# A change to a kernel

A Trainium2 kernel in Tile. Each change is traced through the code before it is run; then its result is given, and at the end why.

## The inputs

From the reference program:

~~~python
D_MODEL = 1024
BATCH = 1
SEQ = 1024
DEPTH = 1
N_META = 16
CHUNK = 128
RET_HEADS = 4
RET_DK = 128
RET_DV = 128
DSA_HEADS = 8
DSA_DH = 64
IDX_HEADS = 8
IDX_DH = 64
TOPK_MAX = 256
D_FF = 4 * D_MODEL
N_BUCKETS = 32
MAX_DISTANCE = 128
ROPE_BASE = 10000.0
EPS = 1e-6
NEG = -1e30
RET_W = RET_HEADS * RET_DV
DSA_W = DSA_HEADS * DSA_DH
D_MIX = RET_W + DSA_W
COL_SIZES = (RET_HEADS * RET_DK, RET_HEADS * RET_DK, RET_W, RET_W,
             DSA_W, DSA_DH, DSA_DH, IDX_HEADS * IDX_DH, IDX_DH, IDX_HEADS)
D_IN = sum(COL_SIZES)
SPLIT_POINTS = tuple(int(v) for v in np.cumsum(COL_SIZES)[:-1])
kernel_name = "hymba_retention_dsa_hybrid"
_drawn_inputs = setup_inputs
def setup_inputs(seed: int = 0) -> dict:
    key = jax.random.key(seed)
    ks = jax.random.split(key, 12)
    f32 = jnp.float32
    nrm = lambda k, s: jax.random.normal(k, s, dtype=f32)
    return {
        "x": nrm(ks[0], (BATCH, SEQ, D_MODEL)),
        "meta_tokens": nrm(ks[1], (N_META, D_MODEL)),
        "norm1_w": 1.0 + 0.02 * nrm(ks[2], (DEPTH, D_MODEL)),
        "w_in": nrm(ks[3], (DEPTH, D_MODEL, D_IN)) * D_MODEL ** -0.5,
        "ret_norm_w": 1.0 + 0.02 * nrm(ks[4], (DEPTH, RET_W)),
        "q_norm_w": 1.0 + 0.02 * nrm(ks[5], (DEPTH, DSA_DH)),
        "k_norm_w": 1.0 + 0.02 * nrm(ks[6], (DEPTH, DSA_DH)),
        "rel_bias": 0.5 * nrm(ks[7], (N_BUCKETS, DSA_HEADS)),
        "w_out": nrm(ks[8], (DEPTH, D_MIX, D_MODEL)) * D_MIX ** -0.5,
        "norm2_w": 1.0 + 0.02 * nrm(ks[9], (DEPTH, D_MODEL)),
        "w_ff1": nrm(ks[10], (DEPTH, D_MODEL, D_FF)) * D_MODEL ** -0.5,
        "w_ff2": nrm(ks[11], (DEPTH, D_FF, D_MODEL)) * D_FF ** -0.5,
    }
def setup_inputs(seed=0):
    import zlib
    import numpy as np
    out = dict(_drawn_inputs(seed))
    spreads = {}
    factors = {'norm1_w': 2.797, 'ret_norm_w': 6.895, 'q_norm_w': 8.0, 'k_norm_w': 8.0, 'norm2_w': 3.298}
    for name, (base, spread) in spreads.items():
        noise = np.random.default_rng([zlib.crc32(name.encode()), seed]).standard_normal(out[name].shape)
        drawn = base * np.exp(spread * noise) if base else spread * noise
        out[name] = __import__('jax').numpy.asarray(drawn.astype(out[name].dtype))
    for name, factor in factors.items():
        out[name] = (out[name] * factor).astype(out[name].dtype)
    return out
~~~

## The kernel

This version passes the check below. Parts that the changes do not touch are left out, as marked.

~~~python
from contextlib import ExitStack
import numpy as np
import concourse.bass as bass
import concourse.tile as tile
from concourse import mybir
from concourse._compat import with_exitstack
F32 = mybir.dt.float32
F32R = mybir.dt.float32r
BF = mybir.dt.bfloat16
I32 = mybir.dt.int32
AF = mybir.ActivationFunctionType
ALU = mybir.AluOpType
PSUM = bass.MemoryType.PSUM
DRAM = bass.MemoryType.DRAM
D = 1024
T = 1024
NM = 16
NB = 8
NK = NM + T
KW = 1088
FF = 4096
NF = FF // 128
EPS = 1e-6
BIG = 1e30
TOPK = 256
RQ, RK, RV, RG, DQ, DK, DV, IQ, IK, IW = 0, 512, 1024, 1536, 2048, 2560, 2624, 2688, 3200, 3264
WIN = 240
WB = 9
SCRATCH = 1024
def shape_constants():
# ... lines 31 to 35 left out
    for b in range(9):
        a = ang[NM + 128 * b:NM + 128 * b + 128] if b < 8 else ang[:NM]
        cos[:len(a), b] = np.cos(a)
        sin[:len(a), b] = np.sin(a)
    lg = np.log(1.0 - 2.0 ** (-5.0 - np.arange(4)))
    i = np.arange(128)
# ... lines 42 to 44 left out
    for h in range(4):
        dec[:, h] = np.exp(-lg[h] * 128.0) * (i[None, :] >= i[:, None])
        vec[:, 0, h] = np.exp(lg[h] * (i + 1.0))
        vec[:, 1, h] = np.exp(lg[h] * (127.0 - i)) * sc
        vec[:NM, 2, h] = np.exp(lg[h] * (15.0 - i[:NM])) * sc
    gam = [float(np.exp(lg[h] * 128)) for h in range(4)]
    L = WIN + 127
# ... lines 52 to 60 left out
    return ident, np.ascontiguousarray(pack), hot, gam
def chunks(n, c0=0):
    k = -(-n // 512)
    out = []
    for j in range(k):
        a, b = (n * j // k) // 64 * 64, (n * (j + 1) // k) // 64 * 64 if j + 1 < k else n
        out.append((c0 + a, b - a))
    return out
@with_exitstack
def layer(ctx, tc, x, meta, norm1_w, w_in, ret_w, q_w, k_w, rel, w_out, norm2_w, w1, w2,
          ident_d, pack_d, hot_d, out, gam):
    nc = tc.nc
    const = ctx.enter_context(tc.tile_pool(name="const", bufs=1))
    wp = ctx.enter_context(tc.tile_pool(name="wp", bufs=1))
    small = ctx.enter_context(tc.tile_pool(name="small", bufs=2))
    pg = ctx.enter_context(tc.tile_pool(name="pg", bufs=1))
    keep = ExitStack()
    kp_ = keep.enter_context(tc.tile_pool(name="keep", bufs=1, side="right"))
    idx = ExitStack()
    px = idx.enter_context(tc.tile_pool(name="px", bufs=1, side="right"))
    stage = ExitStack()
    big = stage.enter_context(tc.tile_pool(name="p1", bufs=1))
    pp = ctx.enter_context(tc.tile_pool(name="pp", bufs=2, space=PSUM))
    dr = ctx.enter_context(tc.tile_pool(name="dr", bufs=1, space=DRAM))
    def psA():
        return pp.tile([128, 512], F32, tag="A", name="psA", bufs=3)
    def psB():
        return pp.tile([128, 512], F32, tag="R", name="psB", bufs=5)
    p2 = {}
    def page(shape, dt, name):
        return pg.tile(shape, dt, tag="pg", name=name, bufs=8)
    def page_b(shape, dt, name):
        return p2["p"].tile(shape, dt, tag="pgb", name=name, bufs=4)
    def u_page(name):
        return page([128, 4, 512], F32R, name)
    def row(name, shape=(128, D)):
        return big.tile(list(shape), F32, tag="row", name=name, bufs=3)
    def bcast(src, n):
        return bass.AP(tensor=src.tensor, offset=src.offset, ap=[[0, 128], [1, n]])
    def shift(pool, n):
        nc.gpsimd.memset(pool.tile([128, n // 4], F32, name="shift", bufs=1), 0.0)
    shift(const, 128)
    shift(small, 224)
    ident = const.tile([128, 128], F32, name="ident")
    nc.sync.dma_start(ident, ident_d)
    nrow = const.tile([128, D], F32, name="nrow", tag="nrow")
    nc.sync.dma_start(nrow, bcast(norm1_w, D))
    nhalf = const.tile([128, 9], F32, name="nhalf")
    nc.vector.memset(nhalf, -0.5)
    epst = {}
    for f in (1.0, 4.0, 64.0):
        epst[f] = const.tile([128, 9], F32, name=f"eps{int(f)}")
        nc.vector.memset(epst[f], EPS * f)
    def rsqrt(ms, k, f=1.0, P=128):
        y = small.tile([128, k], F32, name="rs_y", tag=f"rsy{k}", bufs=1 if k == 9 else 6)
        nc.gpsimd.tensor_tensor(y[:P], ms, epst[f][:P, :k], op=ALU.add)
        nc.gpsimd.tensor_tensor(y[:P], y[:P], nhalf[:P, :k], op=ALU.pow)
        return y
    def norm_T(src, P, dst, u=None):
        ss = small.tile([128, 1], F32, name="ss")
        if u is None:
            u = row("u")
        nc.scalar.activation(u[:P, :D], src, AF.Square, scale=D ** -0.5, accum_out=ss[:P])
        r = rsqrt(ss[:P], 1, 1.0, P)
        nc.vector.scalar_tensor_tensor(u[:P, :D], src, r[:P], nrow[:P], op0=ALU.mult, op1=ALU.mult)
        for dg in range(2):
            tp = psB().rearrange("p (a b) -> p a b", a=4)
            for a in range(4):
                d = 4 * dg + a
                nc.tensor.transpose(tp[:, a, :P], u[:P, 128 * d:128 * d + 128], ident[:P, :P])
            hi, lo = dst(dg)
            nc.scalar.activation(hi, tp[:, :, :P], AF.Copy)
            nc.vector.tensor_tensor(lo, tp[:, :, :P], hi.bitcast(F32), op=ALU.subtract)
    ikh = px.tile([128, KW], F32R, name="ikh")
    ikl = px.tile([128, KW], F32R, name="ikl")
    xin = {}
    for b in (1, 2):
        xin[b] = px.tile([128, D], F32, tag="iq", name="xt", bufs=2)
    uth, utl = [], []
    for t in range(2):
        uth.append([u_page(f"uh{t}{g}") for g in range(2)])
        utl.append([u_page(f"ul{t}{g}") for g in range(2)])
    jk = big.tile([128, 128], BF, name="jk")
    jk_top = big.tile([128, NK], BF, name="jk_top")
    jk_cnt = big.tile([128, NM + 768], BF, name="jk_cnt")
    umh = const.tile([128, 8, NM], F32R, name="umh")
    uml = const.tile([128, 8, NM], F32R, name="uml")
    def load_x(b):
        xt = xin.get(b)
        if xt is None:
            xt = row("xt")
        nc.sync.dma_start(xt[:, :D], x[128 * b:128 * b + 128, :])
        return xt
    altc = [0]
    def split(raw, n, alt=False):
        hi, lo = [wp.tile([128, n], F32R, tag=f"w{k}", name=f"w{k}", bufs=WB) for k in "hl"]
        shp = hi if len(raw.shape) == 2 else hi.rearrange("p (a b) -> p a b", a=raw.shape[1])
        shl = lo if len(raw.shape) == 2 else lo.rearrange("p (a b) -> p a b", a=raw.shape[1])
        nc.scalar.activation(shp, raw, AF.Copy)
        if alt:
            altc[0] += 1
        (nc.vector if alt and altc[0] % 2 else nc.gpsimd).tensor_tensor(shl, raw, shp.bitcast(F32), op=ALU.subtract)
        return hi, lo
    def load_cols(src, slices, d0=0, nd=8, alt=False):
        n = sum(w for _, w in slices)
        hs, ls = [], []
        for d in range(d0, d0 + nd, 2):
            raw = wp.tile([128, 2, n], F32, tag="wr", name="wr", bufs=3)
            w = slices[0][1]
            step = slices[1][0] - slices[0][0] if len(slices) > 1 else 0
            if len(slices) > 2:
                for j in range(2):
                    a = bass.AP(tensor=src.tensor, offset=src[128 * (d + j):, slices[0][0]:].offset,
                                ap=[[src.shape[1], 128], [step, len(slices)], [1, w]])
                    nc.sync.dma_start(raw[:, j].rearrange("p (s w) -> p s w", w=w), a)
            else:
                c = 0
                for s, w in slices:
                    nc.sync.dma_start(raw[:, :, c:c + w],
                                      src[128 * d:128 * d + 256, s:s + w].rearrange("(j p) w -> p j w", p=128))
                    c += w
            for j in range(2):
                h, l = split(raw[:, j], n, alt)
                hs.append(h)
                ls.append(l)
        return hs, ls
    def u_sl(b, d):
        if b == 8:
            return umh[:, d, :], uml[:, d, :]
        o = 128 * (b % 4)
        return uth[b // 4][d // 4][:, d % 4, o:o + 128], utl[b // 4][d // 4][:, d % 4, o:o + 128]
    def proj(ps, b, hs, ls, c0, n):
        P = NM if b == 8 else 128
        for d in range(8):
            uh, ul = u_sl(b, d)
            wh, wl = hs[d][:, c0:c0 + n], ls[d][:, c0:c0 + n]
            nc.tensor.matmul(ps[:P, :n], uh, wh, start=d == 0, stop=False)
            nc.tensor.matmul(ps[:P, :n], ul, wh, start=False, stop=False)
            nc.tensor.matmul(ps[:P, :n], uh, wl, start=False, stop=d == 7)
    def do_norm1(b):
        if b == 8:
            xm = row("xt")
            nc.sync.dma_start(xm[:NM, :D], meta)
            norm_T(xm[:NM, :D], NM, lambda g: (umh[:, 4 * g:4 * g + 4, :], uml[:, 4 * g:4 * g + 4, :]))
        else:
            o = 128 * (b % 4)
            xt = load_x(b)
            norm_T(xt[:, :D], 128, lambda g: (uth[b // 4][g][:, :, o:o + 128], utl[b // 4][g][:, :, o:o + 128]))
    NS = 200
    kn = big.tile([128, 9, 64], F32, name="kn")
    vv = kp_.tile([128, 9, 128], F32R, name="vv")
    absw = const.tile([128, NB, 8], F32, name="absw")
    sgnw = const.tile([128, NB, 8], F32, name="sgnw")
    w8 = const.tile([128, NB, 8], F32, name="w8")
    kss = const.tile([128, 9], F32, name="kss")
    nc.vector.memset(kss, 1.0)
    def small_proj(b, hs, ls):
        P = NM if b == 8 else 128
        ps = psA()
        proj(ps, b, hs, ls, 0, NS)
        s = big.tile([128, NS], F32, name="smp", tag="fg", bufs=2)
        nc.scalar.activation(s[:P], ps[:P, :NS], AF.Copy)
        jk64 = jk[:, :64]
        nc.scalar.activation(jk64[:P], s[:P, 72:136], AF.Square, scale=0.125, accum_out=kss[:P, b:b + 1])
        nc.vector.tensor_copy(kn[:P, b], s[:P, 72:136])
        nc.scalar.activation(vv[:P, b, 0:64], s[:P, 136:200], AF.Copy)
        nc.vector.tensor_tensor(vv[:P, b, 64:128], s[:P, 136:200], vv[:P, b, 0:64].bitcast(F32), op=ALU.subtract)
        if b < 8:
            nc.vector.tensor_scalar(w8[:, b], s[:, 64:72], 8.0 ** -0.5, None, op0=ALU.mult)
            nc.vector.scalar_tensor_tensor(absw[:, b], w8[:, b], -1.0, w8[:, b], op0=ALU.mult, op1=ALU.max)
            nc.scalar.activation(sgnw[:, b], w8[:, b], AF.Sign)
        return s
    def stacks(tp, n, k0, hi, lo, sign):
        k = slice(k0, k0 + n)
        for a in (slice(0, 64), slice(64, 128)):
            nc.scalar.activation(hi[a, k], tp[0:64, :n], AF.Copy, scale=sign)
        for a in (slice(0, 64), slice(64, 128)):
            nc.vector.scalar_tensor_tensor(lo[a, k], tp[0:64, :n], sign, hi[0:64, k].bitcast(F32),
                                           op0=ALU.mult, op1=ALU.subtract)
    def key_T(srcs, k0, hi, lo, sign=1.0):
        tp = psB()
        n = 0
        for s, P in srcs:
            nc.tensor.transpose(tp[0:64, n:n + P], s, ident[:P, :P])
            n += P
        stacks(tp, n, k0, hi, lo, sign)
    ncol = [NM + 128 * (i + 1) for i in range(NB)]
    sc = [None] * NB
    def sc_tile(i, shape, dt, name):
        return kp_.tile(shape, dt, tag=f"sc{i}", name=name)
    def load_small():
        sh, sl = [], []
        lo8 = big.tile([128, 1728], F32R, tag="pk", name="wsl")[:, :8 * NS].rearrange("p (a b) -> p a b", a=8)
        for g in range(4):
            raw = wp.tile([128, 2, NS], F32, tag="wr", name="wrs", bufs=3)
            for c, w0, w in ((0, IK, 72), (72, DK, 128)):
                nc.sync.dma_start(raw[:, :, c:c + w], w_in[256 * g:256 * g + 256, w0:w0 + w].rearrange("(j p) w -> p j w", p=128))
            for j in range(2):
                hi = big.tile([128, NS], F32R, tag=("t1", "t2", "ro", "qkT")[g], name="wsh", bufs=2)
                lo = lo8[:, 2 * g + j]
                nc.scalar.activation(hi, raw[:, j], AF.Copy)
                (nc.vector if j else nc.gpsimd).tensor_tensor(lo, raw[:, j], hi.bitcast(F32), op=ALU.subtract)
                sh.append(hi)
                sl.append(lo)
        return sh, sl
    def index_q(b):
        ps = psA()
        proj(ps, b, ih, il, 0, 512)
        nat = wp.tile([128, 512], F32, tag="rl", name="nat", bufs=2)
        nc.scalar.activation(nat, ps, AF.Copy, scale=0.125)
        tp = psB()
        for c in range(4):
            nc.tensor.transpose(tp[:, 128 * c:128 * c + 128], nat[:, 128 * c:128 * c + 128], ident)
        st = px.tile([128, 8, 128], F32R, tag="iq", name="iq", bufs=2)
        t4 = tp.rearrange("p (c n) -> p c n", c=4)
        q4 = st.rearrange("p (c e) n -> p c e n", e=2)
        for e in range(2):
            a, z = (slice(0, 64), slice(64, 128)) if e == 0 else (slice(64, 128), slice(0, 64))
            nc.scalar.activation(q4[a, :, e], t4[a], AF.Copy)
            nc.vector.tensor_tensor(q4[z, :, e], t4[a], q4[a, :, e].bitcast(F32), op=ALU.subtract)
        return st
    def index(i, st):
        sc[i] = sc_tile(i, [128, ncol[i]], F32, "sc")
        for h in range(8):
            for c0, w in chunks(ncol[i]):
                dst = sc[i][:, c0:c0 + w]
                ps = psB()
                nc.tensor.matmul(ps[:, :w], st[:, h], ikh[:, c0:c0 + w], start=True, stop=False)
                nc.tensor.matmul(ps[:, :w], st[:, h], ikl[:, c0:c0 + w], start=False, stop=True)
                r = big.tile([128, 512], F32, tag="oh", name="rl", bufs=3)
                nc.scalar.activation(r[:, :w], ps[:, :w], AF.Relu, scale=absw[:, i, h:h + 1])
                if h == 0:
                    nc.vector.tensor_scalar(dst, r[:, :w], sgnw[:, i, h:h + 1], None, op0=ALU.mult)
                else:
                    nc.vector.scalar_tensor_tensor(dst, r[:, :w], sgnw[:, i, h:h + 1], dst, op0=ALU.mult, op1=ALU.add)
        diag = sc[i][:, ncol[i] - 128:]
        nc.gpsimd.affine_select(diag, diag, pattern=[[-1, 128]], compare_op=ALU.is_ge, fill=-BIG,
                                base=0, channel_multiplier=1)
    do_norm1(0)
    L = hot_d.shape[1]
    hot = wp.tile([32, L], F32, tag="rl", name="hot", bufs=2)
    nc.sync.dma_start(hot, hot_d)
    relt = const.tile([32, 8], F32, name="relt")
    nc.sync.dma_start(relt, rel)
    g1 = dr.tile([8, L], F32, name="g1")
    gd = dr.tile([128, 8, L], F32, name="gd")
    ps = psA()
    nc.tensor.matmul(ps[:8, :L], relt, hot, start=True, stop=True)
    gt = wp.tile([8, L], F32, tag="rl", name="gt", bufs=2)
    nc.scalar.activation(gt, ps[:8, :L], AF.Copy)
    nc.sync.dma_start(g1, gt)
    g1a = g1[:]
# ... lines 313 to 315 left out
    do_norm1(8)
    ih, il = load_cols(w_in, [(IQ, 512)], alt=True)
    for b in range(NB):
        if b + 2 < NB:
            do_norm1(b + 2)
        sb = small_proj(b, sh, sl)
        key_T([(sb[:, 0:64], 128)], NM + 128 * b, ikh, ikl)
        if b == 0:
            s8 = small_proj(8, sh, sl)
            key_T([(s8[:NM, 0:64], NM)], 0, ikh, ikl)
        if b:
            index(b, index_q(b))
    idx.close()
    sc[0] = sc_tile(0, [128, ncol[0]], F32, "sc")
    nc.gpsimd.memset(sc[0], 0.0)
    nc.gpsimd.affine_select(sc[0][:, NM:], sc[0][:, NM:], pattern=[[-1, 128]], compare_op=ALU.is_ge, fill=BIG,
                            base=0, channel_multiplier=1)
    shift(kp_, 224)
    pk = big.tile([128, 1728], F32, name="pk", tag="pk")
    nc.sync.dma_start(pk[:, :pack_d.shape[1]], pack_d)
    cosT = pk[:, 0:576].rearrange("p (b c) -> p b c", b=9)
    sinT = pk[:, 576:1152].rearrange("p (b c) -> p b c", b=9)
    decT = pk[:, 1152:1664].rearrange("p (h c) -> p h c", h=4)
    vecs = pk[:, 1664:1676].rearrange("p (k h) -> p k h", k=3)
    kgain = const.tile([128, 64], F32, name="kgain")
    nc.sync.dma_start(kgain, bcast(k_w, 64))
    qgain = const.tile([128, 64], F32, name="qgain")
    nc.sync.dma_start(qgain, bcast(q_w, 64))
    shift(const, 288)
    rgain = big.tile([128, 512], F32, name="rgain")
    nc.sync.dma_start(rgain, bcast(ret_w, 512))
    att = ExitStack()
    ap_ = att.enter_context(tc.tile_pool(name="att", bufs=1, side="right"))
    knh = ap_.tile([128, KW], F32R, name="knh")
    knl = ap_.tile([128, KW], F32R, name="knl")
    bias = ap_.tile([128, 8, WIN], F32, name="bias")
    kr = rsqrt(kss, 9)
    for b in range(9):
        P = NM if b == 8 else 128
        nc.vector.scalar_tensor_tensor(kn[:P, b], kn[:P, b], kr[:P, b:b + 1], kgain[:P], op0=ALU.mult, op1=ALU.mult)
    key_T([(kn[:NM, 8], NM)], 0, knh, knl, -1.0)
    for t in range(2):
        key_T([(kn[:, b], 128) for b in range(4 * t, 4 * t + 4)], NM + 512 * t, knh, knl, -1.0)
    gap = gd[:]
    nc.sync.dma_start(bias, bass.AP(tensor=gap.tensor, offset=gap.offset + 127, ap=[[8 * L - 1, 128], [L, 8], [1, WIN]]))
    yrd = dr.tile([128, NB, 512], F32, name="yrd")
    qd = dr.tile([128, NB, 512], F32, name="qd")
    def rotate(ps, P, b, nqk, name):
        src = ps[:P, 0:128 * nqk].rearrange("p (q s c) -> p q s c", q=nqk, s=2)
        t1 = big.tile([128, 2, 2, 64], F32, name="t1", tag="t1", bufs=2)
        t2 = big.tile([128, 2, 2, 64], F32, name="t2", tag="t2", bufs=2)
        nc.vector.tensor_tensor(t1[:P, :nqk], src, cosT[:P, b, None, None, :].to_broadcast([P, nqk, 2, 64]), op=ALU.mult)
        nc.vector.tensor_tensor(t2[:P, :nqk], src, sinT[:P, b, None, None, :].to_broadcast([P, nqk, 2, 64]), op=ALU.mult)
        ro = big.tile([128, 2, 2, 64], F32, name="ro", tag="ro", bufs=2)
        nc.gpsimd.tensor_tensor(ro[:P, :nqk, 0], t1[:P, :nqk, 0], t2[:P, :nqk, 1], op=ALU.subtract)
        nc.gpsimd.tensor_tensor(ro[:P, :nqk, 1], t1[:P, :nqk, 1], t2[:P, :nqk, 0], op=ALU.add)
        return ro.rearrange("p q s c -> p q (s c)")
    st = {}
    def ret_meta(h):
        hs, ls = st["w", h]
        ps = psA()
        proj(ps, 8, hs, ls, 128, 256)
        km = rotate(ps, NM, 8, 1, "km")
        vm = big.tile([128, 128], F32, name="vm", tag="vz", bufs=2)
        nc.scalar.activation(vm[:NM], ps[:NM, 128:256], AF.Copy, scale=vecs[:NM, 2, h:h + 1])
        pd = psB()
        nc.tensor.matmul(pd[:, 0:128], km[:NM, 0], vm[:NM], start=True, stop=True)
        S = big.tile([128, 128], F32, name="S", tag="S", bufs=2)
        nc.scalar.activation(S, pd[:, 0:128], AF.Copy)
        st["S", h] = S
    def ret_in(h, c):
        hs, ls = st["w", h]
        q = c % 4
        if q == 0:
            st["ss", h] = small.tile([128, 4], F32, name="ssr")
            st["oh", h] = big.tile([128, 4, 128], F32, name="oh", tag="oh", bufs=3)
            st["fg", h] = big.tile([128, 4, 128], F32, name="fg", tag="fg", bufs=2)
        ps = psA()
        proj(ps, c, hs, ls, 0, 512)
        ro = rotate(ps, 128, c, 2, "ro")
        vz = big.tile([128, 128], F32, name="vz", tag="vz", bufs=2)
        nc.scalar.activation(vz, ps[:, 256:384], AF.Copy, scale=vecs[:, 1, h:h + 1])
        th = big.tile([128, 128], F32, name="th", tag="th", bufs=2)
        nc.scalar.activation(th, ps[:, 384:512], AF.Tanh, scale=0.5)
        gs = big.tile([128, 128], F32, name="gs", tag="gs", bufs=2)
        nc.vector.tensor_tensor(gs, ps[:, 384:512], rgain[:, 128 * h:128 * h + 128], op=ALU.mult)
        nc.vector.scalar_tensor_tensor(st["fg", h][:, q], th, 1.0, gs, op0=ALU.add, op1=ALU.mult)
        return h, c, ro, vz, st["ss", h], st["oh", h], st["fg", h]
    def ret_out(h, c, ro, vz, ssr, oh, fg):
        q = c % 4
        S = st["S", h]
        tp = psB()
        nc.tensor.transpose(tp[:, 0:128], ro[:, 0], ident)
        nc.tensor.transpose(tp[:, 128:256], ro[:, 1], ident)
        qkT = big.tile([128, 256], F32, name="qkT", tag="qkT", bufs=2)
        nc.scalar.activation(qkT, tp[:, 0:256], AF.Copy)
        p1 = psB()
        nc.tensor.matmul(p1[:, 0:128], qkT[:, 128:256], qkT[:, 0:128], start=True, stop=True)
        if c < 7:
            nc.tensor.matmul(p1[:, 128:256], ro[:, 1], vz, start=True, stop=True)
        sm = big.tile([128, 128], F32, name="sm", tag="sm", bufs=2)
        nc.vector.tensor_tensor(sm, p1[:, 0:128], decT[:, h], op=ALU.mult)
        p2 = psB()
        nc.tensor.matmul(p2[:, 0:128], qkT[:, 0:128], S, start=True, stop=False)
        nc.tensor.matmul(p2[:, 0:128], sm, vz, start=False, stop=True)
        if c < 7:
            Sn = big.tile([128, 128], F32, name="S", tag="S", bufs=2)
            nc.vector.scalar_tensor_tensor(Sn, S, gam[h], p1[:, 128:256], op0=ALU.mult, op1=ALU.add)
            st["S", h] = Sn
        nc.scalar.activation(oh[:, q], p2[:, 0:128], AF.Copy, scale=vecs[:, 0, h:h + 1])
        nc.scalar.activation(jk, oh[:, q], AF.Square, scale=2.0 * 128.0 ** -0.5, accum_out=ssr[:, q:q + 1])
        if q == 3:
            r = rsqrt(ssr, 4, 4.0)
            for j in range(4):
                nc.vector.scalar_tensor_tensor(oh[:, j], oh[:, j], r[:, j:j + 1], fg[:, j], op0=ALU.mult, op1=ALU.mult)
            nc.sync.dma_start(yrd[:, c - 3:c + 1, 128 * h:128 * h + 128], oh)
    hs, ls = load_cols(w_in, [(DQ, 512)], alt=True)
    for b in range(NB):
        ps = psA()
        proj(ps, b, hs, ls, 0, 512)
        p3 = ps.rearrange("p (h c) -> p h c", h=8)
        sq = big.tile([128, 8, 64], F32, tag="fg", name="sq", bufs=2)
        qn = wp.tile([128, 8, 64], F32, tag="rl", name="qn", bufs=2)
        nc.scalar.activation(qn, p3, AF.Copy)
        nc.scalar.activation(sq, qn, AF.Square)
        ssq = small.tile([128, 8], F32, name="ssq")
        nc.vector.tensor_reduce(ssq, sq, axis=mybir.AxisListType.X, op=ALU.add)
        r = rsqrt(ssq, 8, 64.0)
        nc.vector.tensor_tensor(qn, qn, r[:, :, None].to_broadcast([128, 8, 64]), op=ALU.mult)
# ... lines 445 to 454 left out
    at = {}
    kc = [0]
    def open_att():
        at["q"] = page([128, 2, 8, 128], F32R, "qs")
        at["m"] = page([128, 2, 4, WIN], F32, "mb")
    def load_q(i):
        qr = wp.tile([128, 512], F32, tag="rl", name="qr", bufs=2)
        nc.sync.dma_start(qr, qd[:, i])
        tp = psA()
        for c in range(4):
            nc.tensor.transpose(tp[:, 128 * c:128 * c + 128], qr[:, 128 * c:128 * c + 128], ident)
        qst[i] = at["q"][:, i % 2]
        t4 = tp.rearrange("p (c n) -> p c n", c=4)
        q4 = qst[i].rearrange("p (c e) n -> p c e n", e=2)
        for e in range(2):
            a, z = (slice(0, 64), slice(64, 128)) if e == 0 else (slice(64, 128), slice(0, 64))
            nc.scalar.activation(q4[a, :, e], t4[a], AF.Copy)
            nc.vector.tensor_tensor(q4[z, :, e], t4[a], q4[a, :, e].bitcast(F32), op=ALU.subtract)
    def attend_p(i, g):
        n = ncol[i]
        win = wins[i]
        mb = at["m"][:, g]
        u = 2 * i + g
        nc.gpsimd.tensor_tensor(mb[:, :, :win], bias[:, 4 * g:4 * g + 4, WIN - win:],
                                sc[i][:, None, n - win:].to_broadcast([128, 4, win]), op=ALU.add)
        P = []
        sums = small.tile([128, 4], F32, name="sums")
        rs = small.tile([128, 4], F32, name="rs")
        for hh in range(4):
# ... lines 484 to 487 left out
            mn = small.tile([128, len(segs[i])], F32, name="mn", tag=f"mn{len(segs[i])}")
            for k, (c0, w, last) in enumerate(segs[i]):
                ps = psA()
                nc.tensor.matmul(ps[:, :w], qst[i][:, 4 * g + hh, :], knh[:, c0:c0 + w], start=True, stop=False)
                nc.tensor.matmul(ps[:, :w], qst[i][:, 4 * g + hh, :], knl[:, c0:c0 + w], start=False, stop=True)
                nc.vector.tensor_tensor_reduce(
                    out=p[:, c0:c0 + w], in0=ps[:, :w], in1=mb[:, hh, :win] if last else sc[i][:, c0:c0 + w],
                    scale=1.0, scalar=3e38, op0=ALU.add, op1=ALU.min, accum_out=mn[:, k:k + 1])
            m1 = mn
            if len(segs[i]) > 1:
                m1 = small.tile([128, 1], F32, name="m1")
                nc.vector.tensor_reduce(m1, mn, axis=mybir.AxisListType.X, op=ALU.min)
            nc.scalar.activation(p[:, :n], p[:, :n], AF.Exp, scale=-1.0, bias=m1, accum_out=sums[:, hh:hh + 1])
            P.append(p)
            yield
# ... lines 503 to 505 left out
    def attend_v(i, g):
        P, rs = res.pop((i, g))
        if g == 0:
            ydsa[i] = p2["p"].tile([128, 4, 128], F32, tag="yd", name="yd", bufs=4) if i else ap_.tile([128, 4, 128], F32, name="yd0")
        y = ydsa[i]
        pv = psB()
        tiles = [(8, 0, NM)] + [(b, NM + 128 * b, 128) for b in range(i + 1)]
        for k, (b, k0, kp) in enumerate(tiles):
            tp = psB()
            for hh in range(4):
                nc.tensor.transpose(tp[:kp, 128 * hh:128 * hh + 128], P[hh][:, k0:k0 + kp], ident)
            if "h" not in at:
                at["h"] = [page([128, 4, 512], F32R, "ph")]
            kc[0] += 1
            e = kc[0] % 2
            ph, pl = at["h"][e // 2][:, e % 2], at["h"][e // 2][:, 2 + e % 2]
            nc.scalar.activation(ph[:kp], tp[:kp], AF.Copy)
            nc.vector.tensor_tensor(pl[:kp], tp[:kp], ph[:kp].bitcast(F32), op=ALU.subtract)
            nc.tensor.matmul(pv, vv[:kp, b, :], ph[:kp], start=k == 0, stop=False)
            nc.tensor.matmul(pv, vv[:kp, b, :], pl[:kp], start=False, stop=k == len(tiles) - 1)
            yield
        rb = psB()
        for hh in range(4):
            nc.tensor.transpose(rb[:, 128 * hh:128 * hh + 128], rs[:, hh:hh + 1].to_broadcast([128, 128]), ident)
        r4 = rb.rearrange("p (c e n) -> p c e n", c=2, e=2)
        p4 = pv.rearrange("p (c e n) -> p c e n", c=2, e=2)
        tmp = small.tile([128, 2, 128], F32, name="ytmp", tag="ytmp", bufs=1)
        for e in range(2):
            a, z = (slice(0, 64), slice(64, 128)) if e == 0 else (slice(64, 128), slice(0, 64))
            nc.scalar.activation(tmp[a], p4[z, :, e], AF.Copy)
            nc.vector.tensor_tensor(tmp[a], p4[a, :, e], tmp[a], op=ALU.add)
            nc.vector.tensor_tensor(y[a, 2 * g:2 * g + 2], r4[a, :, e], tmp[a], op=ALU.mult)
    nrow = const.tile([128, D], F32, name="nrow2", tag="nrow")
    nc.sync.dma_start(nrow, bcast(norm2_w, D))
    hd = dr.tile([128, NB, D], F32, name="hd")
# ... lines 541 to 543 left out
    def out_prep(ch, b):
        yr = wp.tile([128, 512], F32, tag="rl", name="yr", bufs=2)
        nc.sync.dma_start(yr, yrd[:, b])
        if "y" not in at:
            at["y"] = [[p2["p"].tile([128, 512], F32R, tag="aop", name="ys", bufs=6) for _ in range(4)],
                       page([128, 4, 512], F32R, "ys")]
            at["y"][1] = [at["y"][1][:, k] for k in range(4)]
            at["hp"] = [p2["p"].tile([128, 512], F32, tag="aop", name="hp", bufs=6) for _ in range(2)]
        oc[0] += 1
        hp = at["hp"][oc[0] % 2]
        nc.sync.dma_start(hp, x[128 * b:128 * b + 128, 512 * ch:512 * ch + 512])
        tp = psB()
        for c in range(4):
            nc.tensor.transpose(tp[:, 128 * c:128 * c + 128], yr[:, 128 * c:128 * c + 128], ident)
        ys = [a.rearrange("p (c n) -> p c n", c=4) for a in at["y"][oc[0] % 2]]
        for k, src in enumerate((tp.rearrange("p (c n) -> p c n", c=4), ydsa[b])):
            nc.scalar.activation(ys[k], src, AF.Copy)
            (nc.gpsimd if k else nc.vector).tensor_tensor(ys[2 + k], src, ys[k].bitcast(F32), op=ALU.subtract)
        return ys, hp
    def out_w(ch, alt=False):
        ow[0] = load_cols(w_out, [(512 * ch, 512)], alt=alt)
    def out_mm(ch, b, ys, hp):
        hs, ls = ow[0]
        ps = psB()
        for d in range(8):
            yh, yl = ys[d // 4][:, d % 4], ys[2 + d // 4][:, d % 4]
            nc.tensor.matmul(ps, yh, hs[d], start=d == 0, stop=False)
            nc.tensor.matmul(ps, yl, hs[d], start=False, stop=False)
            nc.tensor.matmul(ps, yh, ls[d], start=False, stop=d == 7)
            yield
        dst = hrow[0][:, b % 2, :512] if b >= 4 and ch == 0 else hp
        nc.vector.tensor_tensor(dst, ps, hp, op=ALU.add)
        nc.sync.dma_start(hd[:, b, 512 * ch:512 * ch + 512], dst)
    def out_piece(ch, b):
        if b == 0:
            out_w(ch, ch == 0)
        pre = out_prep(ch, b)
        yield
        yield from out_mm(ch, b, *pre)
    def spread(*gens):
        live = [[0.5 / n, n, g] for n, g in gens]
        while live:
            e = min(live, key=lambda v: v[0])
            try:
                next(e[2])
                e[0] += 1.0 / e[1]
            except StopIteration:
                live.remove(e)
# ... lines 592 to 609 left out
    def count_ge(g, cand, cnt, jk_):
        for j, i in enumerate(g):
            nc.vector.tensor_scalar(jk_[:, :ncol[i]], sc[i], cand[:, j:j + 1], 0.0, op0=ALU.is_ge, op1=ALU.add,
                                    accum_out=cnt[:, j:j + 1])
    def count_sign(g, cand, cnt):
        for j, i in enumerate(g):
            nc.scalar.activation(jk_top[:, :ncol[i]], sc[i], AF.Sign, scale=-1.0, bias=cand[:, j:j + 1],
                                 accum_out=cnt[:, j:j + 1])
    def topk(g, on_act):
        k = len(g)
        def st(name, dt, bufs=2):
            return small.tile([128, k], dt, name=name, tag=f"{name}{g[0]}", bufs=bufs)
# ... lines 622 to 629 left out
        if on_act:
            nc.vector.tensor_scalar(step, t0, 2.0, 1.0, op0=ALU.mult, op1=ALU.add)
        cand = st("tcand", I32)
        nc.vector.tensor_scalar(cand, t0, 1 << 30, None, op0=ALU.bitwise_xor)
# ... lines 634 to 651 left out
        if on_act:
            up1 = st("tcand", I32)
            nc.gpsimd.tensor_tensor(up1, cand, step, op=ALU.add)
            cnt = st("tcnt", F32)
            count_ge(g, up1.bitcast(F32), cnt, jk_)
            tt = st("tt", I32)
            nc.vector.scalar_tensor_tensor(tt, cnt, TOPK - 0.5, step, op0=ALU.is_ge, op1=ALU.mult)
            fin = st("tfin", I32, 1)
            nc.gpsimd.tensor_tensor(fin, cand, tt, op=ALU.add)
            cand = fin
        thr = cand.bitcast(F32)
        for j, i in enumerate(g):
            n = ncol[i]
            Tj = thr[:, j:j + 1]
            need = small.tile([128, 1], F32, name="need")
            nc.vector.tensor_scalar(jk_[:, :n], sc[i], Tj, 0.0, op0=ALU.is_gt, op1=ALU.add, accum_out=need)
            nc.vector.tensor_scalar(need, need, -1.0, float(TOPK), op0=ALU.mult, op1=ALU.add)
            eq = big.tile([128, NK], BF, tag="eq", name="eq", bufs=1)
            nc.vector.tensor_scalar(eq[:, :n], sc[i], Tj, None, op0=ALU.is_equal)
            cum = row("cum", (128, NK))
            nc.vector.tensor_tensor_scan(cum[:, :n], eq[:, :n], eq[:, :n], 0.0, op0=ALU.add, op1=ALU.max)
            nc.vector.scalar_tensor_tensor(eq[:, :n], cum[:, :n], need, eq[:, :n], op0=ALU.is_le, op1=ALU.mult)
            nc.vector.scalar_tensor_tensor(eq[:, :n], sc[i], Tj, eq[:, :n], op0=ALU.is_gt, op1=ALU.add)
            nc.vector.tensor_scalar(sc[i], eq[:, :n], -BIG, BIG, op0=ALU.mult, op1=ALU.add)
            diag = sc[i][:, n - 128:]
            nc.gpsimd.affine_select(diag, diag, pattern=[[-1, 128]], compare_op=ALU.is_ge, fill=BIG,
                                    base=0, channel_multiplier=1)
    runs = [topk([2, 3, 4, 5], False), topk([1, 6, 7], True)]
    while runs:
        for g in list(runs):
            try:
                next(g)
            except StopIteration:
                runs.remove(g)
    stage.close()
    p2["p"] = ctx.enter_context(tc.tile_pool(name="p2", bufs=1))
    pieces = {4: [(0, 0)], 5: [(0, 1)], 7: [(0, 2)], 9: [(0, 3)], 10: [(1, 0)], 11: [(1, 1)], 12: [(1, 2)],
              13: [(1, 3)], 14: [(1, 4)], 15: [(1, 5)]}
    for u in range(2, 2 * NB):
        i, g = u // 2, u % 2
        if g == 0 and i + 1 < NB:
            load_q(i + 1)
        work = [(4, attend_p(i, g))]
        if u == 2:
            work.append((2, attend_v(0, 0)))
        work.append(((u - 1) // 2 + 2, attend_v((u - 1) // 2, (u - 1) % 2)))
# ... lines 698 to 700 left out
    G = 2
    NP = NF // G
    ADD, SUB = ALU.add, ALU.subtract
    U = {m: [page_b([128, 4, 512], F32R, f"u{m}{k}") for k in "hl"] for m in (2, 4)}
    f1 = [page([128, 4, 4, 128], F32, "f1") for _ in range(2)]
    def norm2(b, src, u):
        ss = small.tile([128, 1], F32, name="ss")
        nc.scalar.activation(u, src, AF.Square, scale=D ** -0.5, accum_out=ss)
        r = rsqrt(ss, 1)
        nc.vector.scalar_tensor_tensor(u, src, r, nrow, op0=ALU.mult, op1=ALU.mult)
# ... lines 711 to 719 left out
        def halves(m, x, eng):
            h, l = [v[:, :, s] for v in U[m]]
            nc.scalar.activation(h, x, AF.Copy)
            eng.tensor_tensor(l, x, h.bitcast(F32), op=SUB)
        def temp():
            if b < 4:
                return wp.tile([128, 4, 128], F32, tag="wr", name="ut", bufs=3)
            return p2["p"].tile([128, 4, 128], F32, tag="yd", name="ut", bufs=4)
        def total(m, x, y, op, eng):
            t = temp()
            nc.vector.tensor_tensor(t, x, y, op=op)
            halves(m, t, eng)
        g1, g2 = f1[0][:, b % 4], f1[1][:, b % 4]
        if b < 4:
            nc.scalar.activation(g1, tps[0], AF.Copy)
            halves(2, tps[0], nc.vector)
            nc.scalar.activation(g2, tps[1], AF.Copy)
            total(4, tps[1], g1, SUB, nc.gpsimd)
        else:
            t = temp()
            nc.scalar.activation(t, tps[0], AF.Copy)
            total(3, t, tps[1], SUB, nc.gpsimd)
            halves(5, tps[1], nc.vector)
            total(6, tps[0], g1, ADD, nc.gpsimd)
            total(7, tps[1], g2, ADD, nc.vector)
            nc.vector.tensor_tensor(g1, tps[1], g1, op=ADD)
    def norms_a():
        nr = [page([128, 2, D], F32, "nr") for _ in range(2)]
        for b in range(4):
            nc.sync.dma_start(nr[b % 2][:, 0], hd[:, b])
            yield from norm2(b, nr[b % 2][:, 0], nr[b % 2][:, 1])
            yield
# ... lines 752 to 754 left out
    big = ctx.enter_context(tc.tile_pool(name="p3", bufs=1, side="right"))
    def page_c(shape, dt, name):
        return big.tile(shape, dt, tag="pgc", name=name, bufs=5)
    hrow.append(page_c([128, 2, D], F32, "hrow"))
    shift(big, 224)
    def load_h(b):
        nc.sync.dma_start(hrow[0][:, b % 2, 512:], hd[:, b, 512:])
    for m, pg_ in ((5, page), (3, page), (6, page_c), (7, page_c)):
        U[m] = [pg_([128, 4, 512], F32R, f"u{m}{k}") for k in "hl"]
    def norm2_b(b):
        if b == 4:
            hrow.append(page([128, 2, D], F32, "un"))
        yield from norm2(b, hrow[0][:, b % 2], hrow[1][:, b % 2])
        if b < 6:
            load_h(b + 2)
    W1 = {2: ("b1", "b2", ADD), 4: ("b2",), 3: ("a1",), 5: ("a1", "a2", ADD), 6: ("b1", "a1", SUB), 7: ("a2", "b2", SUB),
          1: ("a1", "b2", ADD)}
    EVAC = {2: [("1b", 1), ("2b", -1)], 4: [("1b", "+"), ("1a", 1)], 3: [("2a", 1), ("2b", "+")], 5: [("2a", "+"), ("1a", "-")],
            6: [("2b", "+")], 7: [("1a", "+")], 1: [("1a", "+"), ("2b", "+")]}
    FIN = {("1b", 4), ("2a", 5), ("1a", 1), ("2b", 1)}
    ORD = (2, 4, 3, 5, 6, 7, 1)
    groups = [(1, ORD[:2]), (0, ORD), (1, ORD[2:])] + [(p, ORD) for p in range(2, NP)]
    units = [(gi, p, m) for gi, (p, ms) in enumerate(groups) for m in ms]
    hid = {m: dr.tile([128, NP, 512], F32, name=f"hid{m}") for m in ORD}
    HELD = {"1a": 1, "1b": 2, "2b": 4}
    raws = {}
    def w1_load(gi, dg):
        if gi >= len(groups):
            return
        p = groups[gi][0]
        raw = wp.tile([128, 4, 128 * G], F32, tag="wr", name="wr1", bufs=3)
        nc.sync.dma_start(raw, w1[512 * dg:512 * dg + 512, 128 * G * p:128 * G * (p + 1)].rearrange("(a p) f -> p a f", p=128))
        raws[gi, dg] = raw
    def operand(srcs, op, tot=None):
        hi, lo = [wp.tile([128, 512], F32R, tag=f"w{k}", name=f"w{k}", bufs=WB) for k in "hl"]
        s = srcs[0]
        view = (lambda v: v) if len(s.shape) == 2 else (lambda v: v.rearrange("p (a b) -> p a b", a=s.shape[1]))
        if len(srcs) == 2:
            s = view(wp.tile([128, 512], F32, tag="rl", name="sum", bufs=2))
            nc.vector.tensor_tensor(s, *srcs, op=op)
            if tot is not None:
                tot.append(s)
        nc.scalar.activation(view(hi), s, AF.Copy)
        nc.vector.tensor_tensor(view(lo), s, view(hi).bitcast(F32), op=SUB)
        return hi, lo
    wops = {}
    def prep1(n):
        if n >= len(units):
            return
        gi, p, m = units[n]
        if n == 0 or units[n - 1][0] != gi:
            w1_load(gi + 1, 0)
        spec = W1[m]
        srcs = [raws[gi, int(k[1]) - 1][:, :, 128 * "ab".index(k[0]):128 * "ab".index(k[0]) + 128] for k in spec[:2]]
        wops[n] = operand(srcs, spec[2] if len(spec) > 2 else None)
        if n + 1 == len(units) or units[n + 1][0] != gi:
            w1_load(gi + 1, 1)
    C = {}
    AHEAD1 = 4
    def unit1(n):
# ... lines 815 to 817 left out
        ps = psA() if n % 2 else psB()
# ... lines 819 to 824 left out
        for q, how in EVAC[m]:
            if how in (1, -1):
                tag, k = ("yd", 4) if q in ("1a", "2b") else ("aop", 6)
                C[p, q] = p2["p"].tile([128, 512], F32, tag=tag, name="c" + q, bufs=k)
# ... lines 829 to 843 left out
    NO = 4
    NQ = NP // NO
    NS_ = 7
    grp = {}
    ORD2 = (1, 5, 6, 3, 7, 2, 4)
    BOP = {1: ("a1",), 5: ("a2", "a1", SUB), 6: ("a2",), 3: ("b2",), 7: ("a2", "a1", SUB), 2: ("b1",),
           4: ("b1", "a2", SUB)}
    DST = {1: (2,), 5: (5,), 6: (3,), 3: (3,), 7: (5,), 2: (2,), 4: (4,)}
    CONT = {6: 1, 7: 6, 4: 7, 3: 5}
    def behind(t, ap):
        if ap is not None:
            nc.gpsimd.tensor_copy(t[:, 0, 0:1], ap[:, 0:1].bitcast(F32))
    def load_a(k, after=None):
        if k >= NQ * NS_:
            return
        o, m = k // NS_, ORD2[k % NS_]
        grp[o, m] = page_b([128, NO, 512], F32, f"ga{m}")
        behind(grp[o, m], after)
        nc.sync.dma_start(grp[o, m], hid[m][:, NO * o:NO * o + NO])
    def load_b(o, q, after=None):
        if o >= NQ:
            return
        grp[o, q] = (page if q[0] == "a" else page_c)([128, NO, 512], F32, "g" + q)
        behind(grp[o, q], after)
        c0 = 512 * (int(q[1]) - 1)
        r0 = 128 * G * NO * o
        nc.sync.dma_start(grp[o, q], w2[r0:r0 + 128 * G * NO, c0:c0 + 512]
                          .rearrange("(j i p) n -> i p j n", i=G, p=128)["ab".index(q[0])])
    BLOAD = {5: "a1", 6: "a2", 3: "b2", 7: "b1"}
# ... lines 873 to 891 left out
    M = {}
    def load_m(k, after=None):
        b, ch = {2: (0, 0), 5: (4, 1), 3: (0, 1), 4: (4, 0)}[k]
        M[k] = page([128, 4, 512], F32, f"m{k}")
        behind(M[k], after)
        nc.sync.dma_start(M[k], hd[:, b:b + 4, 512 * ch:512 * ch + 512])
    LATE = {0: lambda a: load_a(2, a), 1: lambda a: load_m(5, a), 3: lambda a: load_a(3, a), 6: lambda a: load_m(3, a),
            9: lambda a: load_b(0, "b1", a), 13: lambda a: load_m(4, a)}
    chain = {}
    def store(k, tb):
        t, n = {5: (2, 2), 4: (2, 1), 3: (1, 2), 2: (1, 1)}[k]
        r0 = 512 * (t - 1) + 128 * tb
        nc.sync.dma_start(out[r0:r0 + 128, 512 * (n - 1):512 * n], M[k][:, tb])
# ... lines 905 to 933 left out
    def norm_step(b):
        if b < 8:
            norms[b] = norm2_b(b)
            next(norms[b])
        yield
        if b > 4:
            for _ in norms.pop(b - 1):
                pass
        yield
# ... lines 943 to 958 left out
    for _ in norm_step(7):
# ... lines 960 to 985 left out
_INS = ["x", "meta_tokens", "norm1_w", "w_in", "ret_norm_w", "q_norm_w", "k_norm_w", "rel_bias", "w_out",
        "norm2_w", "w_ff1", "w_ff2"]
def build(nc, inputs):
    arrays, args = {}, []
    def add(name, a):
        arrays[name] = a
        args.append(nc.dram_tensor(name, a.shape, mybir.dt.from_np(a.dtype), kind="ExternalInput").ap())
    for name in _INS:
        a = np.ascontiguousarray(inputs[name])
        if name in ("x", "w_in", "w_out", "w_ff1", "w_ff2"):
            a = a[0]
        add(f"in_{name}_dram", a)
    ident, pack, hot, gam = shape_constants()
    add("ident_dram", ident)
    add("pack_dram", pack)
    add("hot_dram", hot)
    args.append(nc.dram_tensor("out_0_dram", (T, D), F32, kind="ExternalOutput").ap())
    with tile.TileContext(nc, schedule_with_timeline_sim=True) as tc:
        layer(tc, *args, gam)
    return arrays
def kernel(**inputs):
    import concourse.bacc as _bacc
    from concourse.bass_utils import run_bass_kernel_spmd as _run
    nc = _bacc.Bacc("TRN2", target_bir_lowering=False, num_devices=1, dynamic_dma_scratch_size=SCRATCH)
    arrays = build(nc, inputs)
    r = _run(nc, [arrays], core_ids=[0])
    return r.results[0]["out_0_dram"].reshape(1, T, D)
~~~

## The check

Each version is built for the chip and then run in the instruction-level simulator with its race detector on. The run must end, and the outputs must be finite and agree with the reference within bounds. A version can fail by a data race, a semaphore race, a deadlock, NaN or inf, wrong values, a read of memory that it has not written, or a refusal by the build. The simulator fills memory that was never written with NaN and refuses most reads of bytes that still belong to an earlier tile. Tile gives a tile its slot at its first write; tiles of one tag take their slots in the order in which the code first writes them, while other ready work may be reordered; a deadlock over slots is found when the kernel is built. The race detector takes semaphore waits and drains, with what follows from them, as order. Queue order serves between TensorE's matmuls and transposes, except in the row-tile case below; on another engine it does not order a compute instruction's write after an earlier compute instruction's read, whatever the distance. It also counts as data races, when nothing orders them, two engines on one PSUM bank and 32-partition quadrant, reads included; two matmuls from different row tiles of one tiling mode into one bank and quadrant; and two Pool instructions in which different Q7 cores both read or both write the same 16 partitions, the cores being counted from each operand's start partition. A wait on an engine's compute instruction covers its earlier compute instructions. Most reads of SBUF or PSUM bytes last written under another tensor's name are refused, padding included.

## Change 1, to the kernel above

~~~diff
--- before.py
+++ after.py
@@ -15,6 +15,7 @@
 D = 1024
 T = 1024
 NM = 16
+ML = 32
 NB = 8
 NK = NM + T
 KW = 1088
@@ -143,8 +144,8 @@
     jk = big.tile([128, 128], BF, name="jk")
     jk_top = big.tile([128, NK], BF, name="jk_top")
     jk_cnt = big.tile([128, NM + 768], BF, name="jk_cnt")
-    umh = const.tile([128, 8, NM], F32R, name="umh")
-    uml = const.tile([128, 8, NM], F32R, name="uml")
+    um = const.tile([128, 8, ML + NM], F32R, name="um")
+    nc.vector.memset(um.bitcast(F32), 0.0)
     def load_x(b):
         xt = xin.get(b)
         if xt is None:
@@ -185,12 +186,19 @@
                 ls.append(l)
         return hs, ls
     def u_sl(b, d):
-        if b == 8:
-            return umh[:, d, :], uml[:, d, :]
         o = 128 * (b % 4)
         return uth[b // 4][d // 4][:, d % 4, o:o + 128], utl[b // 4][d // 4][:, d % 4, o:o + 128]
+    def proj_meta(hs, ls, c0, n):
+        ps = psA()
+        for d in range(8):
+            nc.tensor.matmul(ps[:ML + NM, :n], um[:, d, :], hs[d][:, c0:c0 + n], start=d == 0, stop=False)
+            nc.tensor.matmul(ps[:NM, :n], um[:, d, :NM], ls[d][:, c0:c0 + n], start=False, stop=d == 7)
+        t, s = [big.tile([128, 256], F32, name="mt", tag="qkT", bufs=2) for _ in range(2)]
+        nc.scalar.activation(t[:NM, :n], ps[ML:ML + NM, :n], AF.Copy)
+        nc.vector.tensor_tensor(s[:NM, :n], ps[:NM, :n], t[:NM, :n], op=ALU.add)
+        return s
     def proj(ps, b, hs, ls, c0, n):
-        P = NM if b == 8 else 128
+        P = 128
         for d in range(8):
             uh, ul = u_sl(b, d)
             wh, wl = hs[d][:, c0:c0 + n], ls[d][:, c0:c0 + n]
@@ -201,7 +209,7 @@
         if b == 8:
             xm = row("xt")
             nc.sync.dma_start(xm[:NM, :D], meta)
-            norm_T(xm[:NM, :D], NM, lambda g: (umh[:, 4 * g:4 * g + 4, :], uml[:, 4 * g:4 * g + 4, :]))
+            norm_T(xm[:NM, :D], NM, lambda g: (um[:, 4 * g:4 * g + 4, :NM], um[:, 4 * g:4 * g + 4, ML:]))
         else:
             o = 128 * (b % 4)
             xt = load_x(b)
@@ -209,22 +217,28 @@
     NS = 200
     kn = big.tile([128, 9, 64], F32, name="kn")
     vv = kp_.tile([128, 9, 128], F32R, name="vv")
-    absw = const.tile([128, NB, 8], F32, name="absw")
-    sgnw = const.tile([128, NB, 8], F32, name="sgnw")
-    w8 = const.tile([128, NB, 8], F32, name="w8")
+    nc.vector.memset(vv[:, 8].bitcast(F32), 0.0)
+    absw = px.tile([128, NB, 8], F32, name="absw")
+    sgnw = px.tile([128, NB, 8], F32, name="sgnw")
+    w8 = px.tile([128, NB, 8], F32, name="w8")
     kss = const.tile([128, 9], F32, name="kss")
     nc.vector.memset(kss, 1.0)
     def small_proj(b, hs, ls):
         P = NM if b == 8 else 128
-        ps = psA()
-        proj(ps, b, hs, ls, 0, NS)
-        s = big.tile([128, NS], F32, name="smp", tag="fg", bufs=2)
-        nc.scalar.activation(s[:P], ps[:P, :NS], AF.Copy)
+        if b == 8:
+            s = proj_meta(hs, ls, 0, NS)
+        else:
+            ps = psA()
+            proj(ps, b, hs, ls, 0, NS)
+            s = big.tile([128, NS], F32, name="smp", tag="fg", bufs=2)
+            nc.scalar.activation(s, ps[:, :NS], AF.Copy)
         jk64 = jk[:, :64]
         nc.scalar.activation(jk64[:P], s[:P, 72:136], AF.Square, scale=0.125, accum_out=kss[:P, b:b + 1])
         nc.vector.tensor_copy(kn[:P, b], s[:P, 72:136])
         nc.scalar.activation(vv[:P, b, 0:64], s[:P, 136:200], AF.Copy)
         nc.vector.tensor_tensor(vv[:P, b, 64:128], s[:P, 136:200], vv[:P, b, 0:64].bitcast(F32), op=ALU.subtract)
+        if b == 8:
+            nc.scalar.activation(vv[ML:ML + NM, b], vv[:NM, b].bitcast(F32), AF.Copy)
         if b < 8:
             nc.vector.tensor_scalar(w8[:, b], s[:, 64:72], 8.0 ** -0.5, None, op0=ALU.mult)
             nc.vector.scalar_tensor_tensor(absw[:, b], w8[:, b], -1.0, w8[:, b], op0=ALU.mult, op1=ALU.max)
@@ -337,9 +351,9 @@
     sinT = pk[:, 576:1152].rearrange("p (b c) -> p b c", b=9)
     decT = pk[:, 1152:1664].rearrange("p (h c) -> p h c", h=4)
     vecs = pk[:, 1664:1676].rearrange("p (k h) -> p k h", k=3)
-    kgain = const.tile([128, 64], F32, name="kgain")
+    kgain = big.tile([128, 64], F32, name="kgain")
     nc.sync.dma_start(kgain, bcast(k_w, 64))
-    qgain = const.tile([128, 64], F32, name="qgain")
+    qgain = big.tile([128, 64], F32, name="qgain")
     nc.sync.dma_start(qgain, bcast(q_w, 64))
     shift(const, 288)
     rgain = big.tile([128, 512], F32, name="rgain")
@@ -367,19 +381,21 @@
         nc.vector.tensor_tensor(t1[:P, :nqk], src, cosT[:P, b, None, None, :].to_broadcast([P, nqk, 2, 64]), op=ALU.mult)
         nc.vector.tensor_tensor(t2[:P, :nqk], src, sinT[:P, b, None, None, :].to_broadcast([P, nqk, 2, 64]), op=ALU.mult)
         ro = big.tile([128, 2, 2, 64], F32, name="ro", tag="ro", bufs=2)
+        if P < 128:
+            nc.gpsimd.memset(ro[:, :nqk], 0.0)
         nc.gpsimd.tensor_tensor(ro[:P, :nqk, 0], t1[:P, :nqk, 0], t2[:P, :nqk, 1], op=ALU.subtract)
         nc.gpsimd.tensor_tensor(ro[:P, :nqk, 1], t1[:P, :nqk, 1], t2[:P, :nqk, 0], op=ALU.add)
         return ro.rearrange("p q s c -> p q (s c)")
     st = {}
     def ret_meta(h):
         hs, ls = st["w", h]
-        ps = psA()
-        proj(ps, 8, hs, ls, 128, 256)
-        km = rotate(ps, NM, 8, 1, "km")
+        kv = proj_meta(hs, ls, 128, 256)
+        km = rotate(kv, NM, 8, 1, "km")
         vm = big.tile([128, 128], F32, name="vm", tag="vz", bufs=2)
-        nc.scalar.activation(vm[:NM], ps[:NM, 128:256], AF.Copy, scale=vecs[:NM, 2, h:h + 1])
+        nc.gpsimd.memset(vm, 0.0)
+        nc.scalar.activation(vm[:NM], kv[:NM, 128:256], AF.Copy, scale=vecs[:NM, 2, h:h + 1])
         pd = psB()
-        nc.tensor.matmul(pd[:, 0:128], km[:NM, 0], vm[:NM], start=True, stop=True)
+        nc.tensor.matmul(pd[:, 0:128], km[:, 0], vm, start=True, stop=True)
         S = big.tile([128, 128], F32, name="S", tag="S", bufs=2)
         nc.scalar.activation(S, pd[:, 0:128], AF.Copy)
         st["S", h] = S
@@ -519,10 +535,13 @@
             kc[0] += 1
             e = kc[0] % 2
             ph, pl = at["h"][e // 2][:, e % 2], at["h"][e // 2][:, 2 + e % 2]
+            if b == 8:
+                ph, pl = at["pm"], at["pm"][ML:]
             nc.scalar.activation(ph[:kp], tp[:kp], AF.Copy)
             nc.vector.tensor_tensor(pl[:kp], tp[:kp], ph[:kp].bitcast(F32), op=ALU.subtract)
-            nc.tensor.matmul(pv, vv[:kp, b, :], ph[:kp], start=k == 0, stop=False)
-            nc.tensor.matmul(pv, vv[:kp, b, :], pl[:kp], start=False, stop=k == len(tiles) - 1)
+            nc.tensor.matmul(pv, vv[:, b, :], ph, start=k == 0, stop=False)
+            if b < 8:
+                nc.tensor.matmul(pv, vv[:, b, :], pl, start=False, stop=k == len(tiles) - 1)
             yield
         rb = psB()
         for hh in range(4):
@@ -685,6 +704,8 @@
                 runs.remove(g)
     stage.close()
     p2["p"] = ctx.enter_context(tc.tile_pool(name="p2", bufs=1))
+    at["pm"] = p2["p"].tile([128, 512], F32R, name="pm")
+    nc.vector.memset(at["pm"].bitcast(F32), 0.0)
     pieces = {4: [(0, 0)], 5: [(0, 1)], 7: [(0, 2)], 9: [(0, 3)], 10: [(1, 0)], 11: [(1, 1)], 12: [(1, 2)],
               13: [(1, 3)], 14: [(1, 4)], 15: [(1, 5)]}
     for u in range(2, 2 * NB):
~~~

### Trace

1. The diff in order.
 - `ML = 32` is new.
 - `umh`/`uml` become `um` [128, 8, 48] F32R in `const`, with a Vector memset through an F32 view.
 - `u_sl` loses its `b == 8` case. `proj_meta` is new: one `psA` tile (tag A), and tiles `t`, `s` [128, 256] F32 in `big` under tag `qkT`, bufs 2. `proj` fixes P at 128.
 - `do_norm1(8)` writes `um[..., :NM]` and `um[..., ML:]`.
 - `vv[:, 8]` is memset. `absw`, `sgnw`, `w8` move from `const` to `px`. `small_proj(8)` uses `proj_meta`, then copies `vv[:16, 8]` to `vv[32:48, 8]`.
 - `kgain`, `qgain` move from `const` to `big`.
 - `rotate` memsets `ro` on Pool when P < 128. `ret_meta` takes `kv` from SBUF, zeroes `vm`, and contracts over 128 partitions.
 - `attend_v` uses `at["pm"]` for b == 8, with one matmul in place of two. `pm` [128, 512] F32R is new in `p2`.

2. `um`. Hi lands in columns 0:16 and lo in 32:48. Columns 16:32 hold the memset's zeros. All 48 stationary columns are thus written under the name `um` before the first matmul. The memset precedes the norm writes in code, and the overlap gives Tile the edge.

3. `proj_meta` arithmetic. `um[:, d, :] x hs[d]` fills `ps[0:16]` with uh·wh and `ps[32:48]` with ul·wh. `um[:, d, :NM] x ls[d]` adds uh·wl onto `ps[0:16]`. Is the start flag wide enough? At d = 0 it is on the matmul of 48 columns, which touches quadrants 0 and 1; the Trainium skill's PSUM page says that clearing goes by bank and written quadrant, so both are covered. The stop flag reaches only `ps[:NM]`; that page says the last flag has no effect on hardware. Adding `ps[0:16]` to `t`, read from `ps[32:48]`, gives the same three terms as before. The Vector add takes one PSUM input and one SBUF input, both starting at partition 0. The values are right.

4. Slots of `t` and `s`. Tag `qkT` in `big` has 2 slots. Who holds them at the first call? In `load_small`, `hi = big.tile([128, NS], F32R, tag=("t1", "t2", "ro", "qkT")[g], name="wsh", bufs=2)` runs for g = 0..3 and j = 0, 1. For g = 3 it creates two tiles of tag `qkT`, `sh[6]` and `sh[7]`. Both slots are filled by the weights for d = 6 and d = 7. The call to `load_small` is in left-out lines (313 to 315, by position), but `sh, sl` are used in the loop that follows, so these tiles come first.

5. Order of use. The loop at b = 0 runs `small_proj(0, sh, sl)`, `key_T`, then `s8 = small_proj(8, sh, sl)`. Inside, `nc.scalar.activation(t[:NM, :n], ...)` is the first write of `t`, the third tile of tag `qkT`. It needs `sh[6]` released. When is that? `proj(ps, b, hs, ls, 0, NS)` reads `hs[d]` for d = 0..7 at every b up to 7, so the last reader of `sh[6]` is in `small_proj(7)`. `s` waits the same way for `sh[7]`.

6. Can Tile run `small_proj(1)` to `small_proj(7)` first, since ready work may be reordered? `small_proj(7)` needs the normalised block 7, from `do_norm1(7)` at b = 5. `norm_T` transposes into `psB()` tiles, tag R, bufs 5, which are first written in code order. The `psB()` of `key_T([(s8[:NM, 0:64], NM)], 0, ikh, ikl)` comes at b = 0, before them. Its first write is `nc.tensor.transpose(tp[0:64, n:n + P], s, ident[:P, :P])` with s = `s8`, and `s8` is `proj_meta`'s `s`. So the transpose for block 7 stands behind one that needs `s8`.

7. The cycle closed: `t` waits for `sh[6]`; `sh[6]` waits for `small_proj(7)`; that waits for the tag R tiles of `do_norm1(7)`; those wait for the tag R tile of the meta `key_T`; that waits for `s`, which needs `t`.
 A second path agrees. `smp` has tag `fg`, bufs 2. `smp` of b = 1 and b = 2 are released only by their `key_T`, which also stand behind the meta one, so `small_proj(3)` cannot evacuate. `index(1)` too needs `ikh[:, 0:16]`. No schedule escapes. In the version before, the meta result went into an `smp` tile of tag `fg`, released after each block, so that tag had no such holder.

8. Later uses of `qkT`. In `ret_meta` and `ret_out` the weights `sh` are gone and each tile is short-lived, so those calls raise nothing more.

9. `vv` and `pm`. `vv[:, 8]` is zero except 0:16 and 32:48, which hold the same values. `pm` is zeroed, then hi goes to 0:16 and lo to 32:48 through `at["pm"][ML:]`. The single matmul gives v·hi + v·lo; k == 0 carries the start, and the b = i tile carries the stop. Nothing is unwritten.

10. `ret_meta`. `km` is zero beyond partition 16 from `nc.gpsimd.memset(ro[:, :nqk], 0.0)`, and `vm` from its own memset. The Pool `tensor_tensor` on `ro[:16]` runs on core 0, the core that zeroed those partitions, and partitions 16 and up are only read by TensorE behind Tile's wait. The product is that of the 16 rows.

11. Space. `const` changes by 1536 - 1024 - 768 - 512 = -768 bytes. `px` gains 768: 8704 + 8192 + 768 = 17664, below `att` at 8704 + 7680 + 2048 = 18432. `big` gains 512, a net -256 in the `att` stage.
 In the `p2` stage: const 6784, pg 67584, wp 36864 + 12288 + 4096 = 53248, keep 4608 + 18944 + 224 = 23776, att 18432, p2 32768 + 8192 + 12288 + 2048 = 55296. The sum is 225120. `small` is about 3500, with parts left out, which together comes close to 229376 - 1024 = 228352. Whether it fits is a narrow question, since `small` is only estimated.
 `absw` and `sgnw` are last used in `index(7, ...)` and `w8` in `small_proj(7)`, before `idx.close()`. `kgain` and `qgain` serve inside the `p1` stage as far as printed.

12. Weighing. The cycle on tag `qkT` holds on every schedule and is met as Tile allots slots during the build. Narrow room in `p2` is only a possibility. The forecast is a deadlock over slots, found when the kernel is built.

Verdict before the run: it deadlocks (chance of passing: 4 in 100).

### Result

The version deadlocked.

~~~text
DeadlockException: Deadlock detected!
Tile nrow2_2078 (needed by I-2079, InstDMACopy from kernel.py::558) is waiting for a slot of tag 'nrow' of pool 'const' (bufs=1); all of that tag's slots are held by nrow_87.
Tile pk_1687 (needed by I-1688, InstDMACopy from kernel.py::349) is waiting for a slot of tag 'pk' (without tag= or offset=, a tile's tag is its name) of pool 'p1' (bufs=1); all of that tag's slots are held by wsl_157.
Tile ro_2150 (needed by I-2151, InstMemset from kernel.py::385) is waiting for a slot of tag 'ro' (without tag= or offset=, a tile's tag is its name) of pool 'p1' (bufs=2); all of that tag's slots are held by wsh_179, wsh_182.
Tile mt_358 (needed by I-360, InstActivation from kernel.py::197) is waiting for a slot of tag 'qkT' of pool 'p1' (bufs=2); all of that tag's slots are held by wsh_188, wsh_191.
Tile wr_1772 (needed by I-1773, InstDMACopy from kernel.py::180) is waiting for a slot of tag 'wr' (without tag= or offset=, a tile's tag is its name) of pool 'wp' (bufs=3); all of that tag's slots are held by wr_1742, wr_1752, wr_1762.
Tile wh_1748 (needed by I-1750, InstActivation from kernel.py::160) is waiting for a slot of tag 'wh' (without tag= or offset=, a tile's tag is its name) of pool 'wp' (bufs=9); all of that tag's slots are held by wh_1744, wh_241, wh_245, wh_251, wh_255, wh_261, wh_265, wh_271, wh_275.
Tile u_680 (needed by I-681, InstActivation from kernel.py::124) is waiting for a slot of tag 'row' of pool 'p1' (bufs=3); all of that tag's slots are held by u_376, u_528, xt_677.
If the tiles on a line above must be live at the same time, raise bufs= for their tag or give some of them another tag.
  line 1031, in kernel: arrays = build(nc, inputs)
  line 1024, in build: with tile.TileContext(nc, schedule_with_timeline_sim=True) as tc:
~~~

## Why change 1 failed

Another version passed the same check. Against the failing version:

~~~diff
--- before.py
+++ after.py
@@ -188,12 +188,15 @@
     def u_sl(b, d):
         o = 128 * (b % 4)
         return uth[b // 4][d // 4][:, d % 4, o:o + 128], utl[b // 4][d // 4][:, d % 4, o:o + 128]
-    def proj_meta(hs, ls, c0, n):
+    def proj_meta(hs, ls, c0, n, tag, bufs):
         ps = psA()
         for d in range(8):
-            nc.tensor.matmul(ps[:ML + NM, :n], um[:, d, :], hs[d][:, c0:c0 + n], start=d == 0, stop=False)
-            nc.tensor.matmul(ps[:NM, :n], um[:, d, :NM], ls[d][:, c0:c0 + n], start=False, stop=d == 7)
-        t, s = [big.tile([128, 256], F32, name="mt", tag="qkT", bufs=2) for _ in range(2)]
+            if d:
+                nc.tensor.matmul(ps[:NM, :n], um[:, d - 1, :NM], ls[d - 1][:, c0:c0 + n], start=False, stop=False)
+            if d == 7:
+                nc.tensor.matmul(ps[:NM, :n], um[:, d, :NM], ls[d][:, c0:c0 + n], start=False, stop=False)
+            nc.tensor.matmul(ps[:ML + NM, :n], um[:, d, :], hs[d][:, c0:c0 + n], start=d == 0, stop=d == 7)
+        t, s = [big.tile([128, 256], F32, name="mt", tag=tag, bufs=bufs) for _ in range(2)]
         nc.scalar.activation(t[:NM, :n], ps[ML:ML + NM, :n], AF.Copy)
         nc.vector.tensor_tensor(s[:NM, :n], ps[:NM, :n], t[:NM, :n], op=ALU.add)
         return s
@@ -226,7 +229,7 @@
     def small_proj(b, hs, ls):
         P = NM if b == 8 else 128
         if b == 8:
-            s = proj_meta(hs, ls, 0, NS)
+            s = proj_meta(hs, ls, 0, NS, "oh", 3)
         else:
             ps = psA()
             proj(ps, b, hs, ls, 0, NS)
@@ -389,7 +392,7 @@
     st = {}
     def ret_meta(h):
         hs, ls = st["w", h]
-        kv = proj_meta(hs, ls, 128, 256)
+        kv = proj_meta(hs, ls, 128, 256, "qkT", 2)
         km = rotate(kv, NM, 8, 1, "km")
         vm = big.tile([128, 128], F32, name="vm", tag="vz", bufs=2)
         nc.gpsimd.memset(vm, 0.0)
~~~

The message's deciding line is `mt_358` waiting for tag `qkT` (bufs=2), "held by wsh_188, wsh_191". `load_small` gives `hi` the tag `("t1", "t2", "ro", "qkT")[g]`, so g = 3 puts `sh[6]` and `sh[7]` in both slots. `proj` reads all eight `hs[d]` in every `small_proj` up to b = 7.

At b = 0, `proj_meta` asks the same tag for `t` and `s`. `s8` feeds the transpose in the meta `key_T`, whose `psB()` tile precedes those of `do_norm1(3)` and later. Those transposes stall and `row` fills: `u_680` waits behind `u_376`, `u_528`, `xt_677`. Later blocks are never normalised, `small_proj(7)` never runs, and `wsh_188` is never released. The `pk`, `ro`, `nrow`, `wr` and `wh` waits are likely downstream.

The rule, tiles of one tag first written in code order, comes from the stated check; the message supplies the holders. The first kernel had the same weight tiles in `qkT`, but its meta result used an `smp` slot of `fg`, freed after each `key_T`.

The repair's `proj_meta(hs, ls, 0, NS, "oh", 3)`, with the `tag, bufs` parameters, cures it: no weight sits in `oh`. `ret_meta` keeps `qkT`, used once the small weights are done. The reordered matmuls do not bear on the cycle.

On a chip. The build stops while the instructions are being ordered, so no program exists and nothing reaches a chip.

The trace in hindsight. The forecast was right. Steps 4 to 7 decided it: two slots, filled by `sh[6]` and `sh[7]`, with the meta `key_T` ahead of later transposes. The message confirms the holders and shows the chain already stuck through tag `row`, which the trace did not name.



Step 4 placed the `load_small` call in left-out lines; the ids `wsh_188`, `wsh_191` before `mt_358` bear it out. Step 11 rested on "about 3500" bytes for `small`, partly unseen; the passing version keeps the same pools and `pm`, so the room suffices. The merged matmul, `um` and `pm` of steps 2, 9 and 10 stand unchanged in that version. Step 3's narrow stop flag was not run, since the passing version ends on the 48-column matmul.

To carry over. When a change gives a new temporary an existing tag, list every tile that already uses that tag, including tags picked by an index, and check that its last reader does not itself depend on the new temporary through another tag's first-write order.
